# A change to a kernel

A Trainium2 kernel in Tile. Each change is traced through the code before it is run; then its result is given, and at the end why.

## The inputs

From the reference program:

~~~python
D_MODEL = 1024
BATCH = 1
SEQ = 256
DEPTH = 1
CHUNK = 64
Q_BLOCK = 128
SSD_INNER = D_MODEL // 2
SSD_HEAD_DIM = 64
SSD_HEADS = SSD_INNER // SSD_HEAD_DIM
SSD_GROUPS = 2
SSD_STATE = 128
SSD_CONV = 4
SSD_BC = SSD_GROUPS * SSD_STATE
XBC_DIM = SSD_INNER + 2 * SSD_BC
MLA_V = 64
MLA_HEADS = (D_MODEL - SSD_INNER) // MLA_V
MLA_NOPE = 64
MLA_ROPE = 32
Q_LORA = 384
KV_LORA = 256
ROPE_BASE = 10000.0
MIX_WIDTH = SSD_INNER + MLA_HEADS * MLA_V
OFF_Z = 0
OFF_XBC = OFF_Z + SSD_INNER
OFF_DT = OFF_XBC + XBC_DIM
OFF_QA = OFF_DT + SSD_HEADS
OFF_KVA = OFF_QA + Q_LORA
OFF_KR = OFF_KVA + KV_LORA
IN_COLS = OFF_KR + MLA_ROPE
N_EXPERTS = 32
TOP_K = 4
D_FF_EXPERT = 1024
SWIGLU_LIMIT = 7.0
SWIGLU_ALPHA = 1.702
MOE_BLOCK = 256
NORM_EPS = 1e-6
MAX_STREAM_OFFSET = 16384
kernel_name = 'hybrid_ssd_mla_moe_stream_block'
~~~

The reference program's inputs, by name, type and shape:

~~~text
x: float32 [1, 256, 1024]
c: float32 [1, 1024]
positions: int32 [1, 256]
w_ada: float32 [1, 1024, 6144]
b_ada: float32 [1, 6144]
pre_mix_norm: float32 [1, 1024]
w_in: float32 [1, 1024, 2216]
conv_w: float32 [1, 4, 1024]
conv_b: float32 [1, 1024]
dt_bias: float32 [1, 8]
a_log: float32 [1, 8]
d_skip: float32 [1, 8]
ssd_norm: float32 [1, 512]
q_a_norm: float32 [1, 384]
w_q_up: float32 [1, 384, 768]
kv_a_norm: float32 [1, 256]
w_kv_up: float32 [1, 256, 1024]
mla_norm: float32 [1, 512]
w_out: float32 [1, 1024, 1024]
post_mix_norm: float32 [1, 1024]
pre_ffn_norm: float32 [1, 1024]
w_router: float32 [1, 1024, 32]
b_router: float32 [1, 32]
w_gate_up: float32 [1, 32, 1024, 2048]
b_gate_up: float32 [1, 32, 2048]
w_down: float32 [1, 32, 1024, 1024]
b_down: float32 [1, 32, 1024]
post_ffn_norm: float32 [1, 1024]
~~~

## The kernel

This version passes the check below. Parts that the changes do not touch are left out, as marked.

~~~python
import math
from contextlib import ExitStack
import numpy as np
import concourse.bass as bass
import concourse.tile as tile
from concourse import mybir
F32 = mybir.dt.float32
F32R = mybir.dt.float32r
BF = mybir.dt.bfloat16
I32 = mybir.dt.int32
U32 = mybir.dt.uint32
AF = mybir.ActivationFunctionType
OP = mybir.AluOpType
AX = mybir.AxisListType
PSUM = bass.MemoryType.PSUM
D = 1024
S = 256
P = 128
TT = S // P
KT = D // P
CHUNK = 64
NE = 32
# ... lines 23 to 37 left out
def constants():
    c = np.zeros((P, IDW + CEND), np.float32)
    i = np.arange(P)
    same = (i[:, None] // CHUNK) == (i[None, :] // CHUNK)
# ... lines 42 to 49 left out
    for t in range(TT):
        c[:, CQ + 2 * t + t] = i < CHUNK
        c[:, CK + 2 * t + t] = np.where(i >= CHUNK, -BIG, 0.0)
    c[:, CE : CE + NE] = np.arange(NE)[None, :]
    return c.base
# ... lines 55 to 60 stand in the diff
    def __init__(self, alloc, tags):
        self.alloc, self.free, self.todo, self.held = alloc, list(tags), [], {}
        self.idle, self.pairs, self.want_small = {"x0"}, [], 0
    def want(self, name, load, pair=False):
        self.want_small += not pair
        self.todo.append((name, load, pair))
    def side(self, load):
        self.todo.append((None, load, None))
    def pump(self):
        while self.todo:
            name, load, pair = self.todo[0]
            if name is not None and not (self.pairs if pair else self.free):
# ... lines 73 to 77 left out
            if not pair:
                self.want_small -= 1
            tag = (self.pairs if pair else self.free).pop(0)
# ... lines 81 to 86 left out
    def join(self, *tags):
        self.idle.update(tags)
        for t in tags:
            i = HALF[t][0]
            if all(u in self.idle for u in PAIRS[i]):
                self.idle -= set(PAIRS[i])
                self.pairs.append(i)
    def take(self, name):
        return self.held[name][0]
    def done(self, name):
        self.add(self.held.pop(name)[1])
    def add(self, *tags):
        for t in tags:
            if isinstance(t, int):
                self.pairs.append(t)
            elif self.want_small and t[0] == "w":
                self.free.append(t)
# ... lines 104 to 106 left out
def body(ctx, tc, a, out, ne=NE):
    nc = tc.nc
    V, A, G, T, SP = nc.vector, nc.scalar, nc.gpsimd, nc.tensor, nc.sync
    sb = ctx.enter_context(tc.tile_pool(name="sb", bufs=1))
    whole = {}
    def tl(shape, name, tag=None, dt=F32):
        tag = tag or name
        if tag not in HALF:
            return sb.tile(shape, dt, tag=tag, name=name)
        i, j = HALF[tag]
        if i not in whole:
            whole[i] = pair(i, "".join(PAIRS[i]))
        return part_of(whole[i], j, shape)
    def pair(i, name, dt=F32):
        whole[i] = sb.tile([P, 4096], dt, tag=f"pair{i}", name=name)
        return whole[i]
# ... lines 123 to 128 left out
    def buffer(name, tag):
        return sb.tile([P, 4096], F32, tag=f"pair{tag}", name=name) if isinstance(tag, int) else tl([P, 2048], name, tag)
# ... lines 131 to 134 left out
    SP.dma_start(early[E_C : E_C + 8, :], a["c"].rearrange("b (k q) -> (b k) q", q=P))
    SP.dma_start(early[E_PM : E_PM + 8, :], a["pre_mix_norm"].rearrange("l (k q) -> (l k) q", q=P))
    SP.dma_start(early[E_B1 : E_B1 + 16, :], a["b_ada"][:, 0:2048].rearrange("l (k q) -> (l k) q", q=P))
# ... lines 138 to 140 left out
    x = tl([P, TT, D], "x")
    for t in range(TT):
        SP.dma_start(x[:, t, :], a["x"].rearrange("b (t p) d -> p (b t) d", p=P)[:, t, :])
# ... lines 144 to 147 left out
    v1, v2, v3 = (tl([P, 2048], f"v{i}", f"v{i}") for i in (1, 2, 3))
    badd = v1[:, 1536:2048]
    V.memset(badd, 0.0)
    brt = tl([P, NE], "brt")
    wr = v2[:, 1792:2048].rearrange("p (k e) -> p k e", k=KT)
    bgr = tl([P, 4, P], "bgr")
    g1b = tl([P, D], "g1b")
    small = []
    def side(dst, src):
        small.append((dst, src))
# ... lines 158 to 162 left out
    for r, src, n in ((0, a["b_ada"][:, 3072:5120], 8), (8, a["pre_ffn_norm"], 4)):
        side(prm2[r : r + n, :], src.rearrange("l (k q) -> (l k) q", q=2 * P))
    rows(R_QA, a["q_a_norm"], 3)
    rows(R_KA, a["kv_a_norm"], 2)
    rows(R_SN, a["ssd_norm"], 4)
# ... lines 168 to 174 stand in the diff
    side(bgr.rearrange("p r q -> p (r q)"), a["b_gate_up"].rearrange("l e (m q) -> (l e m) q", q=4 * P))
    side(g1b, a["post_mix_norm"].to_broadcast([P, D]))
    st_ = Stream(buffer, [f"w{j}" for j in range(RING)])
    w_ada = a["w_ada"].rearrange("l (k p) c -> p (l k) c", p=P)
    w_adh = a["w_ada"].rearrange("l (k p) (s h c) -> p (l k) s h c", p=P, h=2, c=512)
# ... lines 180 to 185 left out
    def ld(view, src):
        def f(t):
            SP.dma_start(view(t), src)
        return f
    def want_mod(h, ks):
        for k0 in ks:
            def f(t, k0=k0):
                tv = t.rearrange("p (k s c) -> p k s c", k=2, s=2)
                for s in range(2):
                    SP.dma_start(tv[:, :, s, :], w_adh[:, k0 : k0 + 2, s, h, :])
            st_.want(f"mod{h}{k0}", f)
    def halves(t):
        return t.rearrange("p (k c) -> p k c", k=2)
# ... lines 199 to 204 left out
    def ld_nat(k0):
        def f(t):
            tv = natv(t)
            SP.dma_start(tv[:, :, 0:392], w_in[:, k0 : k0 + 2, 1536:1928])
            SP.dma_start(tv[:, :, 392:424], w_in[:, k0 : k0 + 2, 2184:2216])
            SP.dma_start(tv[:, :, 424:680], w_in[:, k0 : k0 + 2, 1928:2184])
        return f
    def some(n):
        for _ in range(min(n, len(small))):
            dst, src = small.pop(0)
            def f(dst=dst, src=src):
                tc.keep_in_program_order(SP.dma_start(dst, src))
            st_.side(f)
    want_mod(0, (0, 2, 4, 6))
    for q in range(4):
        st_.want(f"xbc{2 * q}", ld(halves, w_in[:, 2 * q : 2 * q + 2, 512:1536]))
        if q < 2:
            want_mod(1, (4 * q,))
        st_.want(f"nat{2 * q}", ld_nat(2 * q))
        if q < 2:
            want_mod(1, (4 * q + 2,))
    some(8)
    for k0 in range(0, KT, 4):
        st_.want(f"z{k0}", ld(zv, w_in[:, k0 : k0 + 4, 0:512]))
# ... lines 229 to 231 left out
    st_.want("wq0", ld(qv, w_q[:, 0:2, :]))
    some(4)
    st_.want("wkv", ld(halves, w_kv))
    some(2)
    def want_wo(*ks):
        for k0 in ks:
# ... lines 238 to 251 stand in the diff
                SP.dma_start(halfv(t)[:, 4 * j + r0 : 4 * j + r0 + n, c0 : c0 + w], w_dn[ne - 1][:, j, r0 : r0 + n, 512 * ch + c0 : 512 * ch + c0 + w])
            for c0, w in ((0, 256), (256, 256)) if ch else ((0, 512),):
                go(0, 0, 4, c0, w)
                if c0 == 0:
                    go(1, 0, 4, c0, w)
                else:
                    go(1, 0, 2, c0, w)
                    go(1, 2, 2, c0, w)
        return f
    def halfv(t):
        return t.rearrange("p (f c) -> p f c", f=FT)
# ... lines 263 to 268 stand in the diff
            st_.want(f"dn{e}_{j}", ld(lambda t: t, w_dn[e][:, j].rearrange("p r c -> p (r c)")) if e < ne - 1 else ld_last(j), True)
    st_.pump()
    ones = tl([P, P], "ones")
    V.memset(ones, 1.0)
    onesb = tl([P, P], "onesb", dt=BF)
    V.memset(onesb, 1.0)
    epsc = tl([P, 1], "epsc")
    V.memset(epsc, EPS)
    epsw = tl([P, 1], "epsw")
    halfpi = tl([P, 1], "halfpi")
# ... lines 279 to 284 stand in the diff
    cnt = tl([1, NE], "cnt", dt=I32)
    md2 = tl([P, 2, KT], "md2")
    def d_of(q):
        return slice(256 * (q // 2) + q % 2, 256 * (q // 2) + 256, 2)
# ... lines 289 to 292 left out
        A.activation(m, ss, AF.Sqrt, bias=epsc, scale=1.0 / width)
# ... lines 294 to 297 left out
    with ExitStack() as fc:
        ps = fc.enter_context(tc.tile_pool(name="ps", bufs=1, space=PSUM))
        turn = {}
        def bank(name, tag="A"):
            return ps.tile([P, 512], F32, tag=tag, name=name, bufs={"A": 4, "B": 2, "Z": 2}[tag])
# ... lines 303 to 306 left out
        def evac(dst, src, eng=None):
# ... lines 308 to 312 left out
            else:
                A.copy(dst, src)
        def transpose_rows(src, nk, evac_fn, tag, first=0):
            for k0 in range(first, nk, 2):
                b = bank("tr", tag)
                bv = b.rearrange("p (k t q) -> p k t q", k=2, t=TT)
                n = min(2, nk - k0)
                for k in range(n):
                    for t in range(TT):
                        T.transpose(bv[:, k, t, :], src[:, t, (k0 + k) * P : (k0 + k + 1) * P], ident)
                evac_fn(k0, n, b)
        pt = bank("pt", "B")
        T.transpose(pt[:, :E_END], early, ident[:E_END, :E_END])
        prE = tl([P, E_END], "prE")
# ... lines 327 to 333 stand in the diff
        ang = tl([P, TT, 16], "ang")
        for t in range(TT):
            V.tensor_scalar(ang[:, t, :], freq, pos[:, t : t + 1], None, op0=OP.mult)
        MAGIC = 1.5 * 2.0**23
        kk = tl([P, TT, 16], "kk")
        V.tensor_scalar(kk, ang, 1.0 / (2 * math.pi), MAGIC, op0=OP.mult, op1=OP.add)
        V.tensor_scalar(kk, kk, MAGIC, None, op0=OP.subtract)
        rest = 2 * math.pi
        for j, bits in enumerate((7, 9, 11, 24)):
# ... lines 343 to 349 left out
        V.tensor_scalar(ang, ang, 0.5, None, op0=OP.mult)
# ... lines 351 to 354 left out
        A.activation(ch_, ang, AF.Sin, bias=halfpi, scale=-1.0)
        cos = tl([P, TT, 16], "cos")
        sin = tl([P, TT, 16], "sin")
        V.scalar_tensor_tensor(sin, sh_, 2.0, ch_, op0=OP.mult, op1=OP.mult)
        V.scalar_tensor_tensor(cos, sh_, -2.0, sh_, op0=OP.mult, op1=OP.mult)
        V.tensor_scalar(cos, cos, 1.0, None, op0=OP.add)
        ssx = tl([P, TT], "ssx")
        xn = tl([P, TT, D], "xn", "f0")
        for t in range(TT):
            A.activation(xn[:, t, :], x[:, t, :], AF.Square, accum_out=ssx[:, t : t + 1])
        rx = rstd_of(ssx, TT, D, "rx")
        for t in range(TT):
            A.activation(xn[:, t, :], x[:, t, :], AF.Copy, scale=rx[:, t : t + 1])
        hT = tl([P, KT, S], "hT", "f1")
        hThl = pair(4, "hThl", F32R)
        hTh, hTl = (part_of(hThl, j, [P, KT, S]) for j in range(2))
        transpose_rows(xn, KT, lambda k0, n, b: evac(hT[:, k0 : k0 + n, :].rearrange("p k s -> p (k s)"), b[:, : n * S], "a"), "A")
        def split(w, i, n=2048, eng=V, parts=1, heng=A, own=None):
            t = pair(i, "whl", F32R)
            hi = t[:, :n] if own is None else tl([P, 2048], "whi", own, F32R)[:, :n]
            lo = t[:, 2048 : 2048 + n]
            for i in range(parts):
                sl = slice(i * n // parts, (i + 1) * n // parts)
                if heng is A:
                    A.copy(hi[:, sl], w[:, sl])
                else:
                    tc.keep_in_program_order(heng.tensor_copy(hi[:, sl], w[:, sl]))
                eng.tensor_tensor(lo[:, sl], w[:, sl], hi[:, sl], op=OP.subtract)
            return hi, lo
# ... lines 384 to 387 left out
        a1 = tl([P, KT], "a1")
        sel = tl([P, 2], "sel")
        V.memset(sel, 0.0)
        for g in range(4):
# ... lines 392 to 398 stand in the diff
            for k0 in range(0, KT, 2):
                w = st_.take(f"mod{h}{k0}").rearrange("p (k s c) -> p k s c", k=2, s=2)
                for k in range(2):
                    for s in range(2):
                        o = 64 * k + 32 * s
                        T.matmul(b[o : o + 32, :], crep[:, k0 + k, :], w[:, k, s, :], start=k0 == 0, stop=k0 == KT - 2)
# ... lines 405 to 411 stand in the diff
            half = two([P, 2, 4], "mh")
            ksl = slice(4 * h, 4 * h + 4)
            V.tensor_tensor(half, mc[:, 8 * h : 8 * h + 8].rearrange("p (k s) -> p s k", s=2),
                            prE[:, E_B1 : E_B1 + 16].rearrange("p (s k) -> p s k", s=2)[:, :, ksl], op=OP.add)
# ... lines 416 to 430 stand in the diff
                for ct in range(8):
                    mm3(pa[ct // 2][:, ct % 2, :], [v[:, k, ct * P : (ct + 1) * P] for v in w], (hTh[:, k0 + k, :], hTl[:, k0 + k, :]),
                        k0 + k == 0 and ct % 2 == 0, k0 + k == KT - 1, skip_group_check=True)
        def split_nat(q):
            w = [natv(v) for v in split(st_.take(f"nat{2 * q}"), 7, 1360, eng=G)]
            st_.done(f"nat{2 * q}")
            return w
        def in_nat(q, w):
            k0 = 2 * q
            for k in (0, 1):
                for t in range(TT):
                    h = [v[:, k0 + k, t * P : (t + 1) * P] for v in (hTh, hTl)]
# ... lines 443 to 460 stand in the diff
            in_nat(q, wn)
        pt = pn[1][:, 424 : 424 + R_ALL]
        T.transpose(pt[:, :R_END], prm[:R_END, :], ident[:R_END, :R_END])
        for r in range(2):
# ... lines 465 to 468 left out
        qk = pair(7, "qk")
        qkn = part_of(qk, 0, [P, TT, QL + KVL])
        for t in range(TT):
            V.tensor_copy(qkn[:, t, :QL], pn[t][:, 8 : 8 + QL])
            A.copy(qkn[:, t, QL:], pn[2][:, t * 256 : t * 256 + 256])
# ... lines 474 to 480 left out
        ordered = tc.manual_schedule(engines={mybir.EngineType.PE})
# ... lines 482 to 490 left out
        def gate_in(k0):
            zc = zv(st_.take(f"z{k0 - k0 % 4}"))[:, k0 % 4 : k0 % 4 + 2, :]
            if k0 % 4 == 0:
                zts[0] = pair(5 + k0 // 4, "zt", F32R)
            zt = part_of(zts[0], k0 // 2 % 2, [P, 2, 2, 512])
            A.copy(zt[:, 0], zc)
            G.tensor_tensor(zt[:, 1], zc, zt[:, 0], op=OP.subtract)
            if k0 % 4 == 2:
                st_.done(f"z{k0 - 2}")
            for k in range(2):
                for t in range(TT):
                    mm3(pz[t], [v[:, k0 + k, t * P : (t + 1) * P] for v in (hTh, hTl)], [zt[:, j, k, :] for j in range(2)], k0 + k == 0, k0 + k == KT - 1)
            if k0 == KT - 2:
# ... lines 504 to 506 left out
        def rope(dst, src, t, n, cos, sin):
# ... lines 508 to 510 left out
            for m, (o, by) in enumerate(((0, cb), (16, sb_), (16, cb), (0, sb_))):
                V.tensor_tensor(ts_[m], src[:, :, o : o + 16], by, op=OP.mult)
            V.tensor_tensor(dst[:, :, 0:16], ts_[0], ts_[1], op=OP.subtract)
# ... lines 514 to 516 left out
        def q_up(t, h):
            wq0 = st_.take("wq0")
# ... lines 519 to 522 left out
            bv = b[:, :384].rearrange("p (h c) -> p h c", h=4)
            hsl = slice(4 * h, 4 * h + 4)
            A.activation(qn[:, t, hsl, 0:96], bv, AF.Copy, scale=rq[:, t : t + 1])
            rope(qn[:, t, hsl, 64:96], qn[:, t, hsl, 64:96], t, 4, cos, sin)
            if t + h == 2:
                st_.done("wq0")
        def kv_up(t, h):
            wkv = halves(st_.take("wkv"))
# ... lines 531 to 533 left out
            bv = b.rearrange("p (h c) -> p h c", h=4)
            A.activation(kn[:, t, 4 * h : 4 * h + 4, 0:64], bv[:, :, 0:64], AF.Copy, scale=rkv[:, t : t + 1])
            A.activation(vn[:, t, h * 256 : h * 256 + 256].rearrange("p (h c) -> p h c", h=4), bv[:, :, 64:128], AF.Copy, scale=rkv[:, t : t + 1])
            if t + h == 2:
                st_.done("wkv")
# ... lines 539 to 545 stand in the diff
            for h in range(2):
                sl = slice(1024 * h, 1024 * h + 1024)
                if k == 0:
                    tc.keep_in_program_order(V.tensor_scalar(w[:, sl], w[:, sl], crep[:, k, 0:1], None, op0=OP.mult))
                else:
                    tc.keep_in_program_order(V.scalar_tensor_tensor(part_sum[0][:, sl], w[:, sl], crep[:, k, 0:1], part_sum[0][:, sl], op0=OP.mult, op1=OP.add))
            if k == 0:
                part_sum[0] = w
            else:
                st_.done(f"ada1{k}")
        def ada(n=1):
            for _ in range(min(n, len(rows_left))):
# ... lines 558 to 574 stand in the diff
        xc = tl([P, 8, S], "xc", "f1")
        def conv(ct):
            xb = pa[ct // 2][:, ct % 2, :]
            A.activation(xc[:, ct, :], xb, AF.Identity, bias=col(R_CB + ct), scale=col(R_CW + 24 + ct))
            for j in range(3):
                s = 3 - j
                V.scalar_tensor_tensor(xc[:, ct, s:], xb[:, : S - s], col(R_CW + 8 * j + ct), xc[:, ct, s:], op0=OP.mult, op1=OP.add)
# ... lines 582 to 597 left out
        qkx = pair(6, "qkx")
# ... lines 599 to 609 left out
        G.tensor_scalar(e2, ev, 2.0, None, op0=OP.add)
        V.reciprocal(e2, e2)
        G.tensor_scalar(av, av, -1.0, None, op0=OP.mult)
        G.tensor_scalar(dtv, dtv, 0.0, None, op0=OP.max)
        G.tensor_tensor(ev, ev, e2, op=OP.mult)
        G.tensor_tensor(e2, ev, ev, op=OP.mult)
        pl = tl([P, TT, NH], "pl")
        G.tensor_scalar(pl, e2, 2.0 / 17, 2.0 / 15, op0=OP.mult, op1=OP.add)
        for j in (13, 11, 9, 7, 5, 3, 1):
            G.tensor_tensor(pl, pl, e2, op=OP.mult)
            G.tensor_scalar(pl, pl, 2.0 / j, None, op0=OP.add)
        G.tensor_tensor(pl, pl, ev, op=OP.mult)
        G.tensor_tensor(dtv, dtv, pl, op=OP.add)
        da = tl([P, TT, NH], "da")
        G.tensor_tensor(da, dtv, av[:, None, :].to_broadcast([P, TT, NH]), op=OP.mult)
# ... lines 625 to 645 left out
        qkt = pair(7, "qkt")
        qT, kT = (part_of(qkt, j, [P, NH, S]) for j in range(2))
        def qk_tr(h0):
            for src, dst in ((qn, qT), (kn, kT)):
                b = bank("qkt")
                bv = b.rearrange("p (h t q) -> p h t q", h=2, t=TT)
                for h in range(2):
                    for t in range(TT):
                        T.transpose(bv[:AUG, h, t, :], src[:, t, h0 + h, :], ident)
                evac(dst[:AUG, h0 : h0 + 2, :].rearrange("p h s -> p (h s)"), b[:AUG, :])
        onxs = pair(6, "onxs")
        onx = onxs[:, 0:2048]
        on = onx[:, 0:1024].rearrange("p (t c) -> p t c", t=TT)
# ... lines 659 to 661 left out
        at, prs = [], {}
        def score(i):
# ... lines 664 to 666 left out
            bv = b.rearrange("p (h k) -> p h k", h=per)
            for h in range(per):
                T.matmul(bv[:, h, :], qT[:AUG, h0 + h, t * P : (t + 1) * P], kT[:AUG, h0 + h, 0:kl], start=True, stop=True)
            mx = two([P, 4], "mx")
            V.tensor_reduce(mx[:, :per], bv, axis=AX.X, op=OP.max)
            V.tensor_scalar(mx[:, :per], mx[:, :per], -SCALE, None, op0=OP.mult)
            pr = two([P, 512], "pr")
            for h in range(per):
                A.activation(pr[:, h * kl : (h + 1) * kl], bv[:, h, :], AF.Exp, bias=mx[:, h : h + 1], scale=SCALE,
# ... lines 676 to 704 left out
        def sums_of_da():
            b = bank("cs", "B")
            for m, by in enumerate((ublk, cst[:, CB : CB + P])):
                T.matmul(b[:, 16 * m : 16 * m + 16], by, da.rearrange("p t h -> p (t h)"), start=True, stop=True)
# ... lines 709 to 712 left out
            V.tensor_tensor(dte, csa[:, 16:32].rearrange("p (t h) -> p t h", t=TT), cs, op=OP.subtract)
# ... lines 714 to 724 left out
        y = v2[:, 0:1024].rearrange("p (t c) -> p t c", t=TT)
        def xc_tr(ct):
            b = bank("xt", "B")
            bv = b.rearrange("p (t c q) -> p t c q", t=TT, c=2)
            for c in range(2):
                for t in range(TT):
                    T.transpose(bv[:, t, c, :], xc[:, ct + c, t * P : (t + 1) * P], ident)
            bf = b.rearrange("p (t c) -> p t c", t=TT)
            evac(xs[:, :, ct * P : ct * P + 256] if ct < 4 else bn, bf)
            if ct == 2:
                for t in range(TT):
                    V.tensor_tensor(xdt[:, t], heads(xs[:, t, :]), hb(dtv[:, t, :]), op=OP.mult)
                    G.tensor_tensor(xw[:, t], xdt[:, t], hb(dte[:, t, :]), op=OP.mult)
                for t in range(TT):
                    G.tensor_tensor(heads(y[:, t, :]), heads(xs[:, t, :]), hb(hd[:, 2, :]), op=OP.mult)
        cbs = tl([P, TT, 2, P], "cbs")
        def cb():
            b = bank("cb", "B")
            for t in range(TT):
                for g in range(2):
                    ts_ = slice(t * P, (t + 1) * P)
                    T.matmul(b[:, (2 * t + g) * P : (2 * t + g + 1) * P], xc[:, 4 + g, ts_], xc[:, 6 + g, ts_], start=True, stop=True)
            evac(cbs.rearrange("p t g l -> p (t g l)"), b)
        st = []
        def state(c):
# ... lines 750 to 755 left out
            bv = heads(b)
            if c == 0:
                A.copy(pv, bv)
            else:
                V.tensor_tensor(pv, st[-1], hb(dec[:, c - 1, :]), op=OP.mult)
                V.tensor_tensor(pv, pv, bv, op=OP.add)
            st.append(pv)
        def y_off(t):
# ... lines 764 to 775 left out
            G.tensor_tensor(yv[o:], yv[o:], tmp[o:], op=OP.add)
        mds = {}
        def decay(t, h0):
            md = (two([P, 512], "md") if t == 0 else onx[:, 1024 + 128 * h0 : 1536 + 128 * h0]).rearrange("p (h l) -> p h l", h=4)
            b = bank("rr", "B")
            bv = b.rearrange("p (h l) -> p h l", h=4)
            for h in range(4):
                T.matmul(bv[:, h, :], da[:, t, h0 + h : h0 + h + 1].to_broadcast([P, P]), ublk, start=True, stop=True)
            for h in range(4):
                V.scalar_tensor_tensor(md[:, h, :], bv[:, h, :], cs[:, t, h0 + h : h0 + h + 1], cst[:, CM : CM + P],
                                       op0=OP.subtract, op1=OP.add)
            A.activation(md, md, AF.Exp)
            V.tensor_tensor(md, md, cbs[:, t, h0 // 4, None, :].to_broadcast([P, 4, P]), op=OP.mult)
# ... lines 789 to 798 left out
        mix = pair(7, "mix", F32R)
        mixl, mixh = (part_of(mix, j, [P, KT, S]) for j in range(2))
        def ev_mix(off, r):
            def f(k0, n, b):
                for k in range(n):
                    h, bk = mixh[:, off + k0 + k, :], b[:, k * S : (k + 1) * S]
                    A.activation(h, bk, AF.Copy, scale=col(r + k0 + k))
                    V.scalar_tensor_tensor(mixl[:, off + k0 + k, :], bk, col(r + k0 + k), h, op0=OP.mult, op1=OP.subtract)
            return f
        wo, pm = {}, []
        def part(k, i, own=None):
            wo[k] = [halves(v) for v in split(st_.take(f"wo{k}"), i, parts=4, eng=G, heng=G if k >= 4 else A, own=own)]
            st_.done(f"wo{k}")
# ... lines 812 to 815 left out
        tiles = [(t, h) for t in range(TT) for h in range(2)]
        def spread(dst, r, j):
            for h in range(2):
                b = bank("bc", "Z")
                T.matmul(b, ones[32 * (j + h) : 32 * (j + h) + 1, :], ms[r][32 * (j + h) : 32 * (j + h) + 1, :], start=True, stop=True)
                V.tensor_tensor(dst[:, h * 512 : h * 512 + 512], b, dst[:, h * 512 : h * 512 + 512], op=OP.mult)
        s2, a2 = md2[:, 0, :], md2[:, 1, :]
        wra = tl([P, KT, NE], "wra")
        def columns():
            b2 = prT[:, R_B2 : R_B2 + 16].rearrange("p (r h q) -> p r h q", r=2, h=2)
            for r in range(2):
# ... lines 827 to 834 stand in the diff
            sw = tl([P, KT, NE], "sw", "prm")
            V.tensor_tensor(sw, wr, s2[:, :, None].to_broadcast([P, KT, NE]), op=OP.mult)
            sr = tl([P, NE], "sr", "ro1_0")
            V.tensor_reduce(sr, sw.rearrange("p k e -> p e k"), axis=AX.X, op=OP.add)
            b = bank("br", "Z")
            T.matmul(b[:, :NE], ones, sr, start=True, stop=True)
            V.tensor_tensor(brt, b[:, :NE], brt, op=OP.add)
# ... lines 842 to 847 left out
        def half_logits(src, h, tag, eng):
# ... lines 849 to 853 left out
            def use(dst):
                for q in range(4):
                    T.matmul(dst[:, :NE], xq[:, q * P : (q + 1) * P], wra[:, 4 * h + q, :], start=h + q == 0, stop=h * q == 3)
# ... lines 857 to 878 left out
        ada()
        score(1)
        ada()
        ada()
        ada()
# ... lines 884 to 899 left out
        ada()
# ... lines 901 to 908 left out
        ada()
        score(5)
        flip[0] = 0
        turn_p(4)
        values(3)
        part(6, 5)
        decay(0, 4)
        values(4)
# ... lines 917 to 923 stand in the diff
        ro = rstd_of(sso, TT, 512, "ro")
        V.tensor_scalar(on[:, 0, :], on[:, 0, :], ro[:, 0 : 1], None, op0=OP.mult)
        ada()
        V.tensor_scalar(on[:, 1, :], on[:, 1, :], ro[:, 1 : 2], None, op0=OP.mult)
        ada()
        y_diag(0)
        transpose_rows(on, 4, ev_mix(4, R_MN), "A")
        pm += [bank(f"pm{j}") for j in range(4)]
        y_diag(1)
        proj(*tiles[1], (4, 5))
        flip[0] = 0
# ... lines 935 to 947 stand in the diff
                V.tensor_scalar(y[:, t, g * 256 : g * 256 + 256], y[:, t, g * 256 : g * 256 + 256], ry[:, 2 * t + g : 2 * t + g + 1], None, op0=OP.mult)
        spread(g1b, 0, 0)
        proj(*tiles[3], (6, 7))
        columns()
        proj(*tiles[0], (6, 7))
# ... lines 953 to 955 left out
        st_.add(5)
# ... lines 957 to 960 left out
        lg = tl([P, TT, NE], "lg")
# ... lines 962 to 964 left out
        eq = tl([P, TT, NE, 4], "eq", "pt0")
        mskb = tl([P, TT, NE], "mskb", dt=BF)
        def rstd2(ss, r):
            V.tensor_scalar(ss[:, 0:1], ss[:, 0:1], 1.0 / D, EPS, op0=OP.mult, op1=OP.add)
            A.activation(r, ss[:, 1:2], AF.Sqrt, bias=ss[:, 0:1], scale=1.0 / D)
            V.reciprocal(r, r)
        def mixed(t, h):
            sl = slice(h * 512, h * 512 + 512)
            A.activation(scr, pm[2 * t + h], AF.Square, accum_out=ssm[:, t, h : h + 1])
            V.tensor_tensor(pgs[t][:, sl], pm[2 * t + h], g1b[:, sl], op=OP.mult)
        def residual(t):
            rm = tl([P, 1], f"rm{t}")
            rstd2(ssm[:, t, :], rm)
            for h in range(2):
                sl = slice(h * 512, h * 512 + 512)
                V.scalar_tensor_tensor(x[:, t, sl], pgs[t][:, sl], rm, x[:, t, sl], op0=OP.mult, op1=OP.add)
                A.activation(scr, x[:, t, sl], AF.Square, accum_out=ss2[:, t, h : h + 1])
            rstd2(ss2[:, t, :], r2[:, t : t + 1])
        def logits(t):
            V.scalar_tensor_tensor(lg[:, t, :], pl[t][:, :NE], r2[:, t : t + 1], brt, op0=OP.mult, op1=OP.add)
        def chosen(t):
# ... lines 986 to 988 left out
            V.tensor_tensor(eq[:, t], cst[:, CE : CE + NE, None].to_broadcast([P, NE, 4]), ixf[:, t, None, :].to_broadcast([P, NE, 4]), op=OP.is_equal)
            with nc.allow_low_precision(reason="zeros and ones"):
                V.tensor_reduce(mskb[:, t, :], eq[:, t], axis=AX.X, op=OP.add)
        def rank(t):
            b = bank(f"rk{t}")
            if t:
                T.matmul(b[:, :NE], onesb, mskb[:, 0, :], start=True, stop=False)
            T.matmul(b[:, :NE], ltb, mskb[:, t, :], start=t == 0, stop=True)
            V.scalar_tensor_tensor(rkp[:, t, :], b[:, :NE], 1.0, mskb[:, t, :], op0=OP.add, op1=OP.mult)
# ... lines 998 to 1003 left out
        st_.add(4, 6, 7)
        pl = [bank(f"pl{t}") for t in range(TT)]
        use = [half_logits(x[:, 0, :], h, f"md{h}", "av"[h]) for h in range(2)]
# ... lines 1007 to 1011 left out
        use = [half_logits(x[:, 1, :], h, f"pr{h}", "va"[h]) for h in range(2)]
# ... lines 1013 to 1015 left out
        st_.add(8)
# ... lines 1017 to 1020 left out
        pc_ = bank("ct")
        for t in range(TT):
            T.matmul(pc_[0:1, 0:NE], onesb[:, 0:1], mskb[:, t, :], start=t == 0, stop=t == TT - 1)
        tc.keep_in_program_order(V.tensor_copy(cnt, pc_[0:1, 0:NE]))
    mp = ctx.enter_context(tc.tile_pool(name="mp", bufs=1, space=PSUM))
    acc = tl([P, TT, D], "acc", "f1")
    iota = cst[:, CIO : CIO + CAP]
    def gather(e):
# ... lines 1029 to 1031 left out
        pg = mp.tile([P, 512], F32, tag="sm", name="pg")
# ... lines 1033 to 1036 left out
        A.copy(xg, pg)
        return xg
    def gathered(e, xg):
        pg = mp.tile([P, 4, 2, CAP], F32, tag="sm", name="pgt")
        for q in range(4):
            T.transpose(pg[:, q].rearrange("p h s -> p (h s)"), xg[:, d_of(q)], ident)
        xT = tl([P, KT, CAP], "xT", f"pr{e % 2}")
        V.tensor_tensor(xT.rearrange("p (h q) s -> p q h s", h=2), pg, a2.rearrange("p (h q) -> p q h", h=2)[:, :, :, None].to_broadcast([P, 4, 2, CAP]), op=OP.mult)
        V.tensor_tensor(xT, xT, s2[:, :, None].to_broadcast([P, KT, CAP]), op=OP.add)
        return xT
    def halves_of_up():
        return [mp.tile([P, 512], F32, tag="gu", name="gu", bufs=2) for _ in range(2)]
    def up(gu, xT, ws, ks):
        for k in ks:
            for h in range(2):
                for g in range(2):
                    T.matmul(gu[h][64 * g : 64 * g + 64, :], xT[:, k, :], ws(k)[:, g * 1024 + h * 512 : g * 1024 + h * 512 + 512],
                             start=k == 0, stop=k == KT - 1)
    def up_out(gu, tag, copy=V.tensor_copy):
        gs = [tl([P, 512], f"gs{h}", (tag, "md0")[h]) for h in range(2)]
        A.copy(gs[0], gu[0])
        copy(gs[1], gu[1])
        return gs
    def rows_of(c):
        return slice(c, 512, 4)
    def act(e, gs, parts=1):
        tp = [mp.tile([P, 4, 2, CAP], F32, tag="tp", name="tp", bufs=2) for _ in range(2)]
# ... lines 1064 to 1066 left out
        bv = biasT[:, e * 16 : e * 16 + 16].rearrange("p (g f) -> p f g", g=2)
# ... lines 1068 to 1070 left out
        def biased(i):
            fs = slice(i * n, i * n + n)
            for h in range(i * n // 4, (i + 1) * n // 4):
                hs = slice(4 * h, 4 * h + 4)
                V.tensor_tensor(u[:, hs], tp[h], bv[:, hs, :, None].to_broadcast([P, 4, 2, CAP]), op=OP.add)
        biased(0)
        for i in range(parts):
            fs = slice(i * n, i * n + n)
# ... lines 1079 to 1087 left out
    def down(e, ac, wd, swap):
        py = mp.tile([P, 512], F32, tag="py", name="py")
# ... lines 1090 to 1095 left out
    def keep_down(e, py):
# ... lines 1097 to 1099 left out
        A.copy(comb[e & 1][0:64, :], py[0:64, :])
        V.tensor_copy(comb[(e & 1) ^ 1][64:128, :], py[64:128, :])
    def spread_cols(es):
        go = tl([P, TT, 4, CAP], "go", "pt0")
        for t in range(TT):
            for j, ee in enumerate(es):
                V.tensor_scalar(go[:, t, j, :], iota, rkp[:, t, ee : ee + 1], gate[:, t, ee : ee + 1], op0=OP.is_equal, op1=OP.mult)
        return go
    def spread_mats(go, tag="bgr"):
        pg = mp.tile([P, 2, TT, P], F32, tag="sm", name="pgt")
# ... lines 1110 to 1113 left out
        A.copy(gt, pg)
        return gt
    bias_left = [(t, ch) for t in range(TT) for ch in range(2)]
    def scatter(lhs, rhs, bias=None, tag="pc", chs=(0, 1), ts=range(TT)):
        for t in ts:
            for ch in chs:
                pc = mp.tile([P, 512], F32, tag=tag, name="pc", bufs=2)
                if bias is not None and (t, ch) == bias_left[0]:
                    T.matmul(pc, bias[:, t, :], end[0:NE, D + ch * 512 : D + ch * 512 + 512], start=True, stop=False)
                T.matmul(pc, lhs(t, ch), rhs(ch), start=bias is None or (t, ch) != bias_left[0], stop=True)
                V.tensor_tensor(acc[:, t, ch * 512 : ch * 512 + 512], acc[:, t, ch * 512 : ch * 512 + 512], pc, op=OP.add)
    def warm(n):
        b = mp.tile([P, 512], F32, tag="tp", name="warm", bufs=2)
# ... lines 1127 to 1129 left out
    def ov_up(e, rk, wg, tag):
# ... lines 1131 to 1137 left out
        pg = mp.tile([P, 256], F32, tag="sm", name="pgo")
# ... lines 1139 to 1142 left out
        A.copy(xg, pg)
        G.memset(go, 0.0)
        for t in range(TT):
            for j in (0, 2, 4):
                V.tensor_scalar(go[:, t, j, :], io, rk[:, t : t + 1], gate[:, t, e : e + 1], op0=OP.is_equal, op1=OP.mult)
        warm(5)
        pg = mp.tile([P, 2, 4, OV], F32, tag="sm", name="pgp")
        for c in range(2):
            T.transpose(pg[:, c].rearrange("p j s -> p (j s)"), xg[:, c::2], ident)
        xT = tl([P, KT, OV], "xTo", "pv0")
        V.tensor_tensor(xT.rearrange("p (j c) s -> p c j s", c=2), pg, a2.rearrange("p (j c) -> p c j", c=2)[:, :, :, None].to_broadcast([P, 2, 4, OV]), op=OP.mult)
        V.tensor_tensor(xT, xT, s2[:, :, None].to_broadcast([P, KT, OV]), op=OP.add)
        pg = mp.tile([P, TT, 2, P], F32, tag="sm", name="pgq")
# ... lines 1156 to 1158 left out
        A.copy(ovt, pg)
        gu = mp.tile([P, 512], F32, tag="py", name="guo")
        for k in range(KT):
            for j in range(4):
                T.matmul(gu[OV * j : OV * j + OV, :], xT[:, k, :], wg(k)[:, j * 512 : j * 512 + 512], start=k == 0, stop=k == KT - 1)
        gs = tl([P, 512], "gso", "md1")
        A.copy(gs, gu)
        warm(2)
        tp = mp.tile([P, 4, 2, 2, OV], F32, tag="sm", name="tpo")
# ... lines 1168 to 1171 left out
        for g in range(2):
            bv = biasT[:, e * 16 + 8 * g : e * 16 + 8 * g + 8].rearrange("p (h c) -> p c h", h=2)
            V.tensor_tensor(u[:, :, g], tp[:, :, g], bv[:, :, :, None].to_broadcast([P, 4, 2, OV]), op=OP.add)
        V.tensor_scalar(u, u, 7.0, None, op0=OP.min)
# ... lines 1176 to 1180 left out
    def ov_down(wd, ovt):
        py = mp.tile([P, 512], F32, tag="py", name="pyo")
# ... lines 1183 to 1189 left out
        A.copy(yo, py)
        scatter(lambda t, ch: ovt[:, t, ch, :], lambda ch: yo)
    def overflow(e, wg, wd, tag):
        n = nc.values_load(cnt[0:1, e : e + 1], min_val=0, max_val=S)
        with tc.If(n > CAP, label=f"more{e}"):
            rk = tl([P, TT], "rk")
            first = CAP + OV * (e % 2)
            def blocks():
                V.tensor_scalar(rk, rkp[:, :, e], float(first), None, op0=OP.subtract)
                with tc.For_i(0, (n - first + OV - 1) // OV, 1):
                    ov_down(wd, ov_up(e, rk, wg, tag))
                    V.tensor_scalar(rk, rk, float(OV), None, op0=OP.subtract)
            if first == CAP:
                blocks()
            else:
                with tc.If(n > first):
                    blocks()
                V.tensor_scalar(rk, rkp[:, :, e], float(CAP), None, op0=OP.subtract)
                ov_down(wd, ov_up(e, rk, wg, tag))
    def gates_by_expert():
        pg = mp.tile([P, TT, P], F32, tag="sm", name="pgb")
        for t in range(TT):
            T.transpose(pg[:NE, t, :], gate[:, t, :], ident)
# ... lines 1213 to 1223 stand in the diff
    gs = wd = gt = None
    xT = gathered(0, gather(0))
    e4 = tl([P, TT, 4], "e4")
    tc.keep_in_program_order(V.tensor_tensor(e4, m8[:, :, 0:4], m8[:, :, 0:1].to_broadcast([P, TT, 4]), op=OP.subtract))
    A.activation(e4, e4, AF.Exp)
    d4 = tl([P, TT], "d4")
    V.tensor_reduce(d4, e4, axis=AX.X, op=OP.add)
    V.reciprocal(d4, d4)
    V.tensor_tensor(e4, e4, d4[:, :, None].to_broadcast([P, TT, 4]), op=OP.mult)
    for t in range(TT):
        V.tensor_tensor(eq[:, t], eq[:, t], e4[:, t, None, :].to_broadcast([P, NE, 4]), op=OP.mult)
    V.tensor_reduce(gate, eq, axis=AX.X, op=OP.add)
    def weights_down(e):
        ts_ = [st_.take(f"dn{e}_{j}") for j in range(2)]
        if e < ne - 1:
            return lambda f, ch: ts_[f // 4][:, f % 4 * D + ch * 512 : f % 4 * D + ch * 512 + 512]
        return lambda f, ch: halfv(ts_[ch])[:, f, :]
    def weights_up(e):
        ts_ = [st_.take(f"gu{e}_{j}") for j in range(KT // 2)]
        return lambda k: ts_[k // 2][:, k % 2 * 2 * FF : k % 2 * 2 * FF + 2 * FF]
    def finish_down(e, ac, wd):
        keep_down(e, down(e, ac, wd, e & 1))
        for j in range(2):
            st_.done(f"dn{e}_{j}")
# ... lines 1248 to 1253 stand in the diff
        if e == last - 1:
            finish_down(e - 1, ac, wdp)
        if e == last:
            py = down(e - 1, ac, wdp, 0)
            ylp = tl([P, 512], "yl", "pv2")
            A.copy(ylp, py)
        gu = halves_of_up()
        tc.mark_branch_hint_location(f"more{e}", engines=[mybir.EngineType.PE])
        up(gu, xT, wg, range(0, 2))
        if ahead:
            overflow(e, wg, wd, f"pr{(e + ahead) % 2}")
            st_.done(f"gu{e}_0")
# ... lines 1266 to 1278 left out
        gs = up_out(gu, "g1b", A.copy if e == last else V.tensor_copy)
        if not ahead:
            overflow(e, wg, wd, f"pr{(e + ahead) % 2}")
        for j in range(1 if ahead else 0, KT // 2):
            st_.done(f"gu{e}_{j}")
        if e == 9:
            end = late[0]
            bias = gates_by_expert()
        pair = e > 0 and e % 2 == 0
        if pair and e < last - 1:
# ... lines 1289 to 1293 left out
        if pair and e == last - 1:
# ... lines 1295 to 1299 left out
        if e == last - 2:
            xTl = gathered(last, gather(last))
            gtl = spread_mats(spread_cols((last - 1, last - 1, last, last)), "cbs")
# ... lines 1303 to 1309 left out
    def last_scatter(t, i, now=True):
# ... lines 1311 to 1317 left out
        if i == 0:
            V.tensor_scalar(ssf[:, t, 0:1], ssf[:, t, 0:1], 1.0 / D, EPS, op0=OP.mult, op1=OP.add)
        elif i == 1:
            V.scalar_tensor_tensor(ssf[:, t, 1:2], ssf[:, t, 1:2], 1.0 / D, ssf[:, t, 0:1], op0=OP.mult, op1=OP.add)
        else:
            A.activation(ssf[:, t, 2:3], ssf[:, t, 2:3], AF.Sqrt, bias=ssf[:, t, 1:2], scale=1.0 / D)
# ... lines 1324 to 1326 left out
    for i, tag in ((0, "gu"), (1, "pc"), (2, "tp")):
        c0, w = parts[i]
        ch = c0 // 512
        for t in range(TT):
            fin[t, i] = mp.tile([P, 512], F32, tag=tag, name="fin", bufs=2)
# ... lines 1332 to 1336 left out
    ordered = tc.manual_schedule(engines={mybir.EngineType.PE, mybir.EngineType.Activation, mybir.EngineType.DVE})
    ordered.__enter__()
    yl = []
    for i, (c0, w) in enumerate(parts):
        py = mp.tile([P, 512], F32, tag=("py", "sm", "py")[i], name="pyl")
# ... lines 1342 to 1346 left out
        yl.append(tl([P, w], f"yl{i}", ("bn", "pt0", "md1")[i]))
        A.copy(yl[i], py[:, 0:w])
# ... lines 1349 to 1351 left out
    def normed(t, h):
        sl = slice(h * 512, h * 512 + 512)
        rf = ssf[:, t, 2:3]
        if (t, h) == (1, 0):
            A.activation(acc[:, t, sl], acc[:, t, sl], AF.Copy, scale=rf)
            G.tensor_tensor(x[:, t, sl], x[:, t, sl], acc[:, t, sl], op=OP.add)
        else:
            V.scalar_tensor_tensor(x[:, t, sl], acc[:, t, sl], rf, x[:, t, sl], op0=OP.mult, op1=OP.add)
# ... lines 1360 to 1368 left out
    for t, h in ((0, 0), (0, 1), (1, 1), (1, 0)):
        sl = slice(h * 512, h * 512 + 512)
        SP.dma_start(out[0, t * P : (t + 1) * P, sl], x[:, t, sl])
    ordered.__exit__(None, None, None)
_INS = ["x", "c", "positions", "w_ada", "b_ada", "pre_mix_norm", "w_in", "conv_w", "conv_b", "dt_bias", "a_log", "d_skip",
        "ssd_norm", "q_a_norm", "w_q_up", "kv_a_norm", "w_kv_up", "mla_norm", "w_out", "post_mix_norm", "pre_ffn_norm",
        "w_router", "b_router", "w_gate_up", "b_gate_up", "w_down", "b_down", "post_ffn_norm"]
def kernel(**inputs):
# ... lines 1377 to 1382 left out
    out = nc.dram_tensor("out_0", (1, S, D), F32, kind="ExternalOutput").ap()
# ... lines 1384 to 1387 left out
~~~

## The check

Each version is built for the chip and then run in the instruction-level simulator with its race detector on. The run must end, and the outputs must be finite and agree with the reference within bounds. A version can fail by a data race, a semaphore race, a deadlock, NaN or inf, wrong values, a read of memory that it has not written, or a refusal by the build. The simulator fills memory that was never written with NaN and refuses most reads of bytes that still belong to an earlier tile. Tile gives a tile its slot at its first write; tiles of one tag take their slots in the order in which the code first writes them, while other ready work may be reordered; a deadlock over slots is found when the kernel is built.

## Change 1, to the kernel above

~~~diff
--- before.py
+++ after.py
@@ -55,6 +55,7 @@
 R_CW, R_CB, R_QA, R_KA, R_SN, R_MN, R_END, R_B2, R_PF, R_ALL = 0, 32, 40, 43, 45, 49, 53, 53, 69, 77
 E_C, E_PM, E_B1, E_END = 0, 8, 16, 32
 RING = 7
+GATED = 14
 PAIRS = (("w0", "w1"), ("w2", "w3"), ("w4", "w5"), ("w6", "x0"), ("f2", "f3"), ("f4", "f5"), ("f0", "f6"), ("f7", "f8"), ("v1", "v3"))
 HALF = {t: (i, j) for i, p in enumerate(PAIRS) for j, t in enumerate(p)}
 class Stream:
@@ -168,7 +169,7 @@
     rows(R_MN, a["mla_norm"], 4)
     for j, n in enumerate(("dt_bias", "a_log", "d_skip")):
         side(hd[:, j, :], a[n].to_broadcast([P, NH]))
-    for j, o in enumerate((2048, 2560, 5120, 5632)):
+    for j, o in enumerate((2048, 2560)):
         side(badd[32 * j : 32 * j + 1, :], a["b_ada"][:, o : o + 512])
     side(brt, a["b_router"].to_broadcast([P, NE]))
     side(wr.rearrange("p (j r) e -> p j (r e)", r=2), a["w_router"].rearrange("l (j p r) e -> p (l j) (r e)", p=P, r=2))
@@ -238,14 +239,15 @@
             st_.want(f"wo{k0}", ld(halves, w_out[:, k0 : k0 + 2, :]))
     for r in (1, 2):
         want_wo(*{2: (4, 6)}.get(r, ()))
-        for k in range(KT):
-            st_.want(f"ada{r}{k}", ld(lambda t: t, w_ada[:, k, 2048 * r : 2048 * r + 2048]))
-            some(1)
+        for k in range(0, KT, r):
+            st_.want(f"ada{r}{k}", ld(lambda t: t, w_ada[:, k, 2048:4096]) if r == 1 else ld(halves, w_ada[:, k : k + 2, 4096:5120]))
+            some(r)
     want_wo(0, 2)
     late = []
     def ld_end(t):
         SP.dma_start(t[:, 0:D], a["post_ffn_norm"].to_broadcast([P, D]))
         SP.dma_start(t[0:NE, D : 2 * D], a["b_down"].rearrange("l e d -> (l e) d"))
+        SP.dma_start(t[NE : NE + 1, D : 2 * D], a["b_ada"][:, 5120:6144])
     def ld_last(ch):
         def f(t):
             def go(j, r0, n, c0, w):
@@ -263,6 +265,9 @@
     for e in range(ne):
         if e == 8:
             st_.side(lambda: late.append(tl([P, 2 * D], "end", "v2")) or ld_end(late[0]))
+        if e == GATED:
+            for k in (0, 4):
+                st_.want(f"gate{k}", ld(lambda t: t.rearrange("p (k c) -> p k c", k=4), w_ada[:, k : k + 4, 5120:6144]), True)
         for j in range(KT // 2):
             st_.want(f"gu{e}_{j}", ld(lambda t: t, w_gu[e][:, j]), True)
         for j in range(2):
@@ -279,6 +284,7 @@
     V.memset(halfpi, math.pi / 2)
     scr = tl([P, 512], "scr", dt=BF)
     prT = tl([P, P], "prT")
+    crep = tl([P, KT, 32], "crep")
     biasT = tl([P, 4 * P], "biasT")
     gate = tl([P, TT, NE], "gate")
     rkp = tl([P, TT, NE], "rkp")
@@ -327,7 +333,6 @@
         V.tensor_copy(prE, pt[:, :E_END])
         cact = tl([P, KT], "cact")
         A.activation(cact, prE[:, E_C : E_C + KT], AF.Silu)
-        crep = v2[:, 1536:1792].rearrange("p (k e) -> p k e", k=KT)
         V.tensor_copy(crep, cact[:, :, None].to_broadcast([P, KT, 32]))
         pos = tl([P, TT], "pos")
         V.tensor_copy(pos, posi)
@@ -392,7 +397,6 @@
             V.memset(sel[32 * g : 32 * g + 1, g % 2 : g % 2 + 1], 1.0)
         pn = [bank("pn0", "B")]
         mc = pn[0][:, 440:456]
-        last_mod = [None]
         sums = {}
         def mod_sum(h):
             b = bank("mo", "Z")
@@ -405,7 +409,7 @@
                 st_.done(f"mod{h}{k0}")
             sums[h] = two([P, 512], "md")
             A.copy(sums[h], b)
-        def mod_use(h):
+        def mod_use(h, between=()):
             for j in range(4):
                 T.matmul(mc[:, 8 * h + 2 * j : 8 * h + 2 * j + 2], sums[h][:, j * P : (j + 1) * P], sel, start=h + j == 0, stop=True,
                          skip_group_check=True)
@@ -416,15 +420,36 @@
             V.scalar_tensor_tensor(a1[:, ksl], half[:, 1, :], 1.0, prE[:, E_PM + 4 * h : E_PM + 4 * h + 4], op0=OP.add, op1=OP.mult)
             for j in range(4):
                 k = 4 * h + j
+                if between and j == 0:
+                    between[0](0)
                 A.activation(hTh[:, k, :], hT[:, k, :], AF.Identity, bias=half[:, 0, j : j + 1], scale=a1[:, k : k + 1])
+                if between and j == 1:
+                    between[0](1)
                 tm = v2[:, 1024 + S * (j % 2) : 1024 + S * (j % 2) + S]
                 V.tensor_scalar(tm, hT[:, k, :], a1[:, k : k + 1], half[:, 0, j : j + 1], op0=OP.mult, op1=OP.add)
-                last_mod[0] = V.tensor_tensor(hTl[:, k, :], tm, hTh[:, k, :], op=OP.subtract)
+                V.tensor_tensor(hTl[:, k, :], tm, hTh[:, k, :], op=OP.subtract)
+                if between and j < 2:
+                    between[1](j)
         pa = []
         def split_xbc(q):
             w = [halves(v) for v in split(st_.take(f"xbc{2 * q}"), 5 + q % 2, parts=2)]
             st_.done(f"xbc{2 * q}")
             return w
+        def split_first():
+            w = st_.take("xbc0")
+            t = pair(5, "whl", F32R)
+            def hi(j):
+                A.copy(t[:, 1024 * j : 1024 * j + 1024], w[:, 1024 * j : 1024 * j + 1024])
+            def lo(j):
+                sl = slice(1024 * j, 1024 * j + 1024)
+                V.tensor_tensor(t[:, 2048:][:, sl], w[:, sl], t[:, sl], op=OP.subtract)
+            return [halves(t[:, :2048]), halves(t[:, 2048:])], (hi, lo)
+        def in_first(w):
+            for k in (0, 1):
+                for i, j in ((0, 0), (0, 1), (1, 0)):
+                    for ct in range(8):
+                        T.matmul(pa[ct // 2][:, ct % 2, :], w[i][:, k, ct * P : (ct + 1) * P], (hTh, hTl)[j][:, k, :],
+                                 start=i + j + k == 0 and ct % 2 == 0, stop=False, skip_group_check=True)
         def in_xbc(q, w):
             k0 = 2 * q
             for k in (0, 1):
@@ -443,18 +468,21 @@
                     mm3(pn[t][:, :424], h, [v[:, k, 0:424] for v in w], k0 + k == 0 and t == 1, k0 + k == KT - 1, skip_group_check=True)
                     mm3(pn[2][:, t * 256 : t * 256 + 256], h, [v[:, k, 424:680] for v in w], k0 + k + t == 0, k0 + k == KT - 1,
                         skip_group_check=True)
-        mod_sum(0)
-        mod_use(0)
+        with tc.manual_schedule(engines={mybir.EngineType.Activation, mybir.EngineType.DVE}):
+            mod_sum(0)
+            wx, between = split_first()
+            mod_use(0, between)
+        st_.done("xbc0")
         pa += [bank(f"pa{j}").rearrange("p (c s) -> p c s", c=2) for j in range(4)]
         pn += [bank("pn1", "B"), bank("pn2", "Z")]
         for q in range(4):
-            if q == 0:
-                with tc.issue_after(last_mod[0].ins):
-                    wx = split_xbc(q)
-            else:
+            if q:
                 wx = split_xbc(q)
             wn = split_nat(q)
-            in_xbc(q, wx)
+            if q:
+                in_xbc(q, wx)
+            else:
+                in_first(wx)
             if q == 1:
                 mod_sum(1)
                 mod_use(1)
@@ -539,7 +567,7 @@
         mm = {}
         ms = []
         WEIGHED = 5
-        rows_left = [(1, k) for k in range(WEIGHED, KT)] + [(1, 0)] + [(2, k) for k in range(KT)]
+        rows_left = [(1, k) for k in range(WEIGHED, KT)] + [(1, 0)] + [(2, k) for k in range(0, KT, 2)]
         part_sum = {}
         def weighed(k):
             w = st_.take(f"ada1{k}")
@@ -558,17 +586,18 @@
                 r, k = rows_left.pop(0)
                 if (r, k) == (1, WEIGHED) or r == 2 and k == 0:
                     mm[r] = bank(f"mm{r}", "Z")
-                done = (r, k) in ((1, 0), (2, KT - 1))
+                done = (r, k) in ((1, 0), (2, KT - 2))
                 w = st_.take(f"ada{r}{k}")
-                by = ones[:, 0:32] if (r, k) == (1, 0) else crep[:, k, :]
                 for j in range(4):
+                    by = ones[:, 0:32] if (r, k) == (1, 0) else crep[:, k + (r - 1) * (j // 2), :]
                     T.matmul(mm[r][32 * j : 32 * j + 32, :], by, w[:, 512 * j : 512 * j + 512], start=k == (WEIGHED if r == 1 else 0), stop=done)
                 st_.done(f"ada{r}{k}")
                 if done:
                     ms.append(v2[:, 1024:1536] if r == 1 else tl([P, 512], "ms1", "cbs"))
-                    own, oth = (slice(0, 64), slice(64, 128)) if r == 1 else (slice(64, 128), slice(0, 64))
-                    V.tensor_tensor(ms[r - 1][own, :], mm[r][own, :], badd[own, :], op=OP.add)
-                    A.copy(ms[r - 1][oth, :], mm[r][oth, :])
+                    own = slice(0, 64 if r == 1 else 0)
+                    if r == 1:
+                        V.tensor_tensor(ms[0][own, :], mm[r][own, :], badd[own, :], op=OP.add)
+                    A.copy(ms[r - 1][own.stop :, :], mm[r][own.stop :, :])
         def shared_key(t):
             rope(krr[:, t], dtk[:, t, None, 8:40], t, 1, cos, sin)
             V.tensor_copy(kn[:, t, :, 64:96], krr[:, t].to_broadcast([P, NH, 32]))
@@ -827,8 +856,11 @@
                 b = bank("mt2", "Z")
                 for q in range(4):
                     T.transpose(b[:, q * P : (q + 1) * P], ms[r][:, d_of(q)], ident)
-                bv = b.rearrange("p (q j m) -> p j q m", q=4, j=4)[:, 2 - 2 * r : 4 - 2 * r, :, 0]
-                V.tensor_tensor(md2[:, r, :].rearrange("p (h q) -> p h q", h=2), bv, b2[:, r], op=OP.add)
+                bv = b.rearrange("p (q j m) -> p j q m", q=4, j=4)[:, :, :, 0]
+                mv = md2[:, r, :].rearrange("p (h q) -> p h q", h=2)
+                V.tensor_tensor(mv, bv[:, 2:4], b2[:, r], op=OP.add)
+                if r:
+                    V.tensor_tensor(mv, mv, bv[:, 0:2], op=OP.add)
             V.scalar_tensor_tensor(a2, a2, 1.0, prT[:, R_PF : R_PF + KT], op0=OP.add, op1=OP.mult)
             V.tensor_tensor(wra, wr, a2[:, :, None].to_broadcast([P, KT, NE]), op=OP.mult)
         def shift_logits():
@@ -917,7 +949,6 @@
         decay(1, 0)
         flip[0] = 1
         turn_p(5)
-        ada()
         decay(1, 4)
         values(5)
         y_off(1)
@@ -935,13 +966,10 @@
         bias_columns()
         proj(*tiles[0], (4, 5))
         part(0, 6, "f1")
-        ada()
         ry = rstd_of(ssy.rearrange("p t g -> p (t g)"), 4, 256, "ry")
         proj(*tiles[3], (4, 5))
         proj(*tiles[2], (4, 5))
         part(2, 4)
-        ada()
-        ada()
         proj(*tiles[1], (6, 7))
         for t in range(TT):
             for g in range(2):
@@ -1213,11 +1241,25 @@
         gT = tl([NE, TT, P], "gT", "prm")
         A.copy(gT, pg[:NE])
         return gT
+    gm = []
+    def last_gate():
+        b = mp.tile([P, 512], F32, tag="pc", name="mg", bufs=2)
+        for k in range(KT):
+            w = st_.take(f"gate{k - k % 4}")
+            for h in range(2):
+                o = 64 * (k % 2) + 32 * h
+                T.matmul(b[o : o + 32, :], crep[:, k, :], w[:, k % 4 * D + h * 512 : k % 4 * D + h * 512 + 512], start=k < 2, stop=k >= KT - 2)
+        for k in (0, 4):
+            st_.done(f"gate{k}")
+        gm.append(tl([P, 512], "gm", "cbs"))
+        A.copy(gm[0], b)
     def gain():
         for h in range(2):
             sl = slice(h * 512, h * 512 + 512)
             b = mp.tile([P, 512], F32, tag="pc", name="bc", bufs=2)
-            T.matmul(b, ones[64 + 32 * h : 65 + 32 * h, :], ms[1][64 + 32 * h : 65 + 32 * h, :], start=True, stop=True)
+            T.matmul(b, ones[NE : NE + 1, :], end[NE : NE + 1, D + h * 512 : D + h * 512 + 512], start=True, stop=False)
+            for o in (32 * h, 64 + 32 * h):
+                T.matmul(b, ones[o : o + 1, :], gm[0][o : o + 1, :], start=False, stop=o >= 64)
             V.tensor_tensor(end[:, sl], b, end[:, sl], op=OP.mult)
         return end[:, 0:D]
     G.memset(acc, 0.0)
@@ -1248,6 +1290,8 @@
     bias = None
     last = ne - 1
     for e in range(ne):
+        if e == GATED:
+            last_gate()
         wg = weights_up(e)
         wdp, wd = wd, weights_down(e)
         ahead = e in (0, 2, 3, last)
~~~

### Trace

1. Hunks in order.
- `GATED = 14`.
- `badd` side loads: rows 0 and 32 only.
- `ada2k` becomes four loads of two k rows, columns 4096:5120; `ld_end` adds row 32 of `end`, columns D:2D, from `b_ada[5120:6144]`.
- `gate0`, `gate4` wanted as pair buffers before `gu14_*`.
- `crep` becomes its own tile [P, 8, 32], outside `v2`.
- `last_mod` removed; `mod_use` gets `between` hooks; `split_first` (pair5) and `in_first` (banks `pa`, tag A) are new.
- `manual_schedule` on ACT and DVE around `mod_sum(0)`, `split_first`, `mod_use(0)`; `issue_after` removed.
- `rows_left` and `ada`: r=2 has 4 entries, bank `mm2` (tag Z), evacuation into `ms1` (tag "cbs").
- `columns`: r=1 adds two partition groups.
- Four `ada()` calls removed.
- `last_gate` (PSUM tag "pc", SBUF `gm` on "cbs"); `gain` becomes a group of three matmuls.

2. Stream. `st_.done("xbc0")` comes after `mod_use(0, between)`, where `lo(1)` last reads `w`, so the pumped load follows every reader in program order. `some(r)` counts: 8×1 + 4×2 = 16, as before, with two fewer entries in `small`. `gate` tile: [P, 4096] viewed as k=4, c=1024, matching `w_ada[:, k:k+4, 5120:6144]`. `last_gate` runs at the top of e=14 before `weights_up(14)`. By then `gu13_*` are done, `dn13_0/1` are still held, and `gate0`, `gate4` have their pairs. Their `done` pumps again, and `gu14_0..3`, `dn14_0/1` are held as for any expert. The take order matches the want order.

3. `split_first`. j=0: `hi(0)` writes t[0:1024], ACT writes `hTh[0]`, DVE writes `hTl[0]`, `lo(0)` reads t[0:1024] and writes t[2048:3072]. j=1: `hTh[1]`, `hi(1)` into t[1024:2048], `hTl[1]`, `lo(1)` into t[3072:4096]. Each `lo` follows its `hi`. Does the fixed order form a cycle? ACT: copy `sums`, hi(0), hTh0, hTh1, hi(1), hTh2, hTh3. ACT waits on DVE only for `half` and `a1`, which come before any DVE instruction that waits on ACT's hi or hTh. Of the instructions under `manual_schedule`, PE's `mc` waits only on the `sums` copy. No cycle. `xbc0` is wanted straight after four `mod0` tiles, within the ring of 7.

4. `in_first`. Bank pa[c] holds ct=2c and 2c+1 in columns 0:256 and 256:512. At k=i=j=0, even ct has `start`, which clears the bank's bits; odd ct then overwrites with the bits clear. Later matmuls add. Terms (0,0), (0,1), (1,0) give hi·hi, hi·lo, lo·hi for k=0,1; `in_xbc(1)` continues at k0=2 without `start`. Both operands are F32R. Closed by `start=i + j + k == 0 and ct % 2 == 0`.

5. `ada` for r=2. Tile layout (k2, 1024): j=0,1 are row k, columns 4096:4608 and 4608:5120; j=2,3 are row k+1. `by = crep[:, k + j // 2]` matches. k=0 starts all four quadrants, k=6 stops. Partitions 0:64 hold even-k sums, 64:128 odd-k sums. `own = slice(0, 0)`, so `A.copy` takes `[0:, :]`, all 128 partitions. For r=1, k + 0: unchanged.

6. `columns`. r=0: `bv[:, 2:4]` as before (2−0:4−0). r=1: groups 2,3 plus `b2`, then groups 0,1. Index h picks column half h in both, so even plus odd k is summed. Each instruction has one PSUM input. Values agree with the former `bv[:, 0:2]` of the full sum.

7. Count of `ada` calls: `rows_left` falls from 12 to 8 and four calls go. Printed calls left: 1, 3, 1, 1, then 2 around `ro` = 8, against 12 before. The count agrees exactly; `ms[1]` is made at the last one, before `columns()`. That call now precedes `y_diag`. `ms1` takes tag "cbs" after `decay(1, 4)`, the last printed reader of `cbs`, so the slot frees. `mm2` holds one Z slot of two from the fifth call; `pz` allocation lines are left out.

8. `last_gate`. k=0: quadrants 0 and 32 with `start`; k=1: 64 and 96 with `start`; k=2..7 add; k=6,7 stop. These are column tiles on disjoint quadrants of one bank, with K=128 from partition 0. `crep` no longer lives in `v2`, which `end` takes at e=8, so it survives. `gm` on "cbs": `ms1` is dead after `columns`. `gm` lives until `gain`, while `gtl = spread_mats(..., "cbs")` is written at e == last−2. If `gain()` is called after that, the single slot would be contested. The call of `gain()` is left out. The earlier code read `ms[1]`, also tag "cbs", in `gain`, so the call must already precede `gtl`; whether it follows e=14 is in the unprinted lines.

9. `gain`, values. Row 32 of `end` is written by `ld_end`, beside `b_down` rows 0:32; `scatter` reads only `end[0:NE]`. h=0: bias row, then `gm` partitions 0 and 64; h=1: bias row, then 32 and 96. These are the even and odd sums of half h. The sum is right if the three writes are ordered. `badd` rows 64, 96 are no longer read.

10. `gain`, bank access. All three matmuls write partitions 0:128 of the same tile `b`, one bank. Their operands have K=1 and start at different SBUF partitions. The Trainium skill, TensorE: Matmul & The Clock Gate, says the row tile comes from where `lhsT`/`rhs` start, and that matmuls in distinct row groups run concurrently, starting nanoseconds apart. h=0: row tiles 32, 0, 64. h=1: row tiles 32, 32, 96. So h=0 has three different row tiles aimed at one bank × every quadrant, and h=1 has two. Does anything separate them? They share the PE queue, and between two TensorE instructions Tile gives queue order only; no semaphore or other engine's work lies between the lines. The Trainium skill, PSUM — Partial Sum Buffer, states that different row tiles cannot access one bank at the same time, that software must synchronise them, and that such writes raise a collision or give wrong sums. In-order start and finish does not prevent overlap of 512-column streams. The old `gain` issued one matmul per `b`, and `spread` does likewise, a fresh bank for each row tile. The conflict is new.

11. Space: `crep` adds 8×32×4 = 1 KiB per partition; the total cannot be formed from the printed lines. PSUM tags are unchanged.

12. Weighing. Steps 2 to 9 close, apart from unprinted placement of `gain()` and Z-slot use, which could only matter as possibilities. Step 10 holds on every schedule: `T.matmul(b, ones[NE : NE + 1, :], ...)` followed by `T.matmul(b, ones[o : o + 1, :], ...)` at o=0 and 64 write one bank from different row tiles with nothing but queue order. The forecast is a PSUM bank conflict, reported as a data race at the first pass of `gain`, with a build refusal of the same pattern as the lesser alternative.

Verdict before the run: it fails with a data race (chance of passing: 22 in 100).

### Result

The version failed with a data race.

~~~text
PsumBankConflict: PSUM bank conflict (core 0): PE WRITE(bc_8982) and the earlier PE WRITE(bc_8982) both use PSUM bank 7, partitions 0-31, and nothing orders them: the earlier instruction is PE instruction #2258 and engine PE is only synchronized with PE instructions through #2229. PSUM collision: two Tensor Engine matmuls from different row tiles (stationary operands at SBUF partitions 32 and 0, tiling mode 32x128) write the same PSUM bank quadrant (partitions 0-127 and 0-127) without ordering. The PE array runs different row tiles of one tiling mode concurrently; on trn2 this is NRT error 1004 (PSUM_COLLISION) at 4 or more fp32 columns per matmul and silently wrong sums at 1-2 columns.
Prior Instruction I-8983 :  PE Matmult out=[dt.float32@bc_8982_set:[[512, 128], [1, 512]]] in=[dt.float32@end_4253_set+66560:[[2048, 1], [1, 512]], dt.float32@ones_97_set+4096:[[128, 1], [1, 128]]] start_tensor_calc=True stop_tensor_calc=False tile_size=(32, 128) tile_position=(32, 0) 
Current Instruction I-8984 :  PE Matmult out=[dt.float32@bc_8982_set:[[512, 128], [1, 512]]] in=[dt.float32@gm_7061_set:[[512, 1], [1, 512]], dt.float32@ones_97_set:[[128, 1], [1, 128]]] start_tensor_calc=False stop_tensor_calc=False tile_size=(32, 128) tile_position=(0, 0) 
~~~

## Trying a fix

Step 10 found this fault. I-8983 is the bias matmul in `gain`, row tile (32, 0), from `ones[NE : NE + 1, :]`; I-8984 is the `gm` matmul at o = 0, row tile (0, 0). Both write `bc_8982`. The repair here sums without separate 32-row tiles: `sel` already selects rows 0 and 64, or 32 and 96.

~~~diff
--- before.py
+++ after.py
@@ -1258,7 +1258,6 @@
             sl = slice(h * 512, h * 512 + 512)
             b = mp.tile([P, 512], F32, tag="pc", name="bc", bufs=2)
-            T.matmul(b, ones[NE : NE + 1, :], end[NE : NE + 1, D + h * 512 : D + h * 512 + 512], start=True, stop=False)
-            for o in (32 * h, 64 + 32 * h):
-                T.matmul(b, ones[o : o + 1, :], gm[0][o : o + 1, :], start=False, stop=o >= 64)
+            T.matmul(b, sel[0 : NE + 1, 1:2].to_broadcast([NE + 1, P]), end[0 : NE + 1, D + h * 512 : D + h * 512 + 512], start=True, stop=False)
+            T.matmul(b, sel[:, h : h + 1].to_broadcast([P, P]), gm[0], start=False, stop=True)
             V.tensor_tensor(end[:, sl], b, end[:, sl], op=OP.mult)
         return end[:, 0:D]
~~~

Column 1 of `sel` is zero on partitions 0-31 and one on 32, so the first matmul takes only the bias row. The second, over all 128 partitions, adds both sums. Both start at partition 0 with overlapping rows, as the pair in `scatter` likely does. No space is added. The risks are a left-out line that reuses `sel`, the mixed row counts of 33 and 128, and a later fault that this one hid; they weigh little. Chance of passing: 86 in 100.

The patched version passed the check.

The run confirms the sum and its order in the simulator; the patched version was not run on a chip. The patch cures the fault: both matmuls of `gain` start at partition 0 on overlapping rows, and the even and odd sums meet inside one contraction. Nothing of the change is given up. The forecast's remark on `scatter` rests on left-out lines for its second operand. The printed lines show no other such place.

## Why change 1 failed

The deciding rule is that different row tiles may not write one bank at the same time and that software must order them. The Trainium skill, PSUM — Partial Sum Buffer, states it and reports error 1004 at 4 or more fp32 columns, so a chip would be harmed too. Before the change, `gain` issued one matmul per `b`, as `spread` still does, so no second row tile wrote that tile.

The trace in hindsight. Step 10 decided it, and it holds. Steps 7 and 8 rested on left-out lines: the `pz` allocation and the call of `gain()`. Step 2 took the held pairs at e=14 partly from unprinted loop lines. The run reached `gain` with `gm` as an operand, so the build found no slot deadlock on "cbs" or Z, and the build refusal named in step 12 did not occur. The runs showed no second fault. The patched version keeps the lines of steps 2 to 7 and the matmuls of step 8, and its outputs agree with the reference in the simulator.

To carry over. When a change sums several matmuls of few rows into one PSUM tile, list the start partition of each `lhsT`/`rhs`: different starts are different row tiles, and queue order on TensorE does not keep row tiles of one tiling mode apart where they write the same bank and the same quadrant.
